# A change to a kernel

A Trainium2 kernel in Tile. Each change is traced through the code before it is run; then its result is given, and at the end why.

## The inputs

From the reference program:

~~~python
D_MODEL = 1024
BATCH = 1
SEQ = 256
DEPTH = 2
GRID_W = 64
CTX_LEN = 256
N_GROUPS = 4
GROUP_W = D_MODEL // 4
MIX_W = 4 * GROUP_W
SUB_W = GROUP_W // N_GROUPS
CHUNK = 128
POOL_WINDOWS = (2, 4, 8, 16)
MLA_HEADS = 4
QK_NOPE = 64
QK_ROPE = 32
V_HEAD = 64
QK_HEAD = QK_NOPE + QK_ROPE
Q_LORA = 3 * D_MODEL // 16
KV_LORA = D_MODEL // 8
ROPE_BASE = 10000.0
Q_BLOCK = 128
D_FF = 7 * D_MODEL // 2
N_EXPERTS = 8
TOP_K = 2
N_ADA = 6
EPS = 1e-6
N_DENSE = (DEPTH + 1) // 2
N_MOE = DEPTH // 2
OFF_A = 0
OFF_B = OFF_A + 2 * GROUP_W
OFF_CQ = OFF_B + GROUP_W
OFF_CKV = OFF_CQ + Q_LORA
OFF_CKR = OFF_CKV + KV_LORA
OFF_D = OFF_CKR + QK_ROPE
IN_W = OFF_D + GROUP_W
kernel_name = 'hybrid_parallel_groups_dit_block'
_drawn_inputs = setup_inputs
def setup_inputs(seed: int = 0) -> dict:
    key = jax.random.key(seed)
    ks = iter(jax.random.split(key, 40))
    def nrm(shape, scale):
        return jax.random.normal(next(ks), shape, jnp.float32) * scale
    def gain(shape, noise=0.02):
        return 1.0 + nrm(shape, noise)
    D = D_MODEL
    return {
        'x': nrm((BATCH, SEQ, D), 1.0),
        'c': nrm((BATCH, D), 1.0),
        'ctx': nrm((BATCH, CTX_LEN, D), 1.0),
        'c_ctx': nrm((D,), 1.0),
        'ada_w': nrm((DEPTH, D, N_ADA * D), 0.5 * D ** -0.5),
        'ada_b': nrm((DEPTH, N_ADA * D), 0.02),
        'norm1_g': gain((DEPTH, D)),
        'w_in': nrm((DEPTH, D, IN_W), D ** -0.5),
        'gmlp_norm_g': gain((DEPTH, GROUP_W)),
        'spatial_w': nrm((DEPTH, N_GROUPS, CHUNK, CHUNK), CHUNK ** -0.5),
        'spatial_b': gain((DEPTH, N_GROUPS, CHUNK)),
        'pool_w': nrm((DEPTH, N_GROUPS, SUB_W, SUB_W), SUB_W ** -0.5),
        'pool_scale': gain((DEPTH, GROUP_W), 0.1),
        'q_norm_g': gain((DEPTH, Q_LORA)),
        'w_uq': nrm((DEPTH, Q_LORA, MLA_HEADS * QK_HEAD), Q_LORA ** -0.5),
        'kv_norm_g': gain((DEPTH, KV_LORA)),
        'w_ukv': nrm((DEPTH, KV_LORA, MLA_HEADS * (QK_NOPE + V_HEAD)), KV_LORA ** -0.5),
        'qk_q_g': gain((DEPTH, QK_HEAD)),
        'qk_k_g': gain((DEPTH, QK_HEAD)),
        'fourier_w': nrm((DEPTH, GROUP_W, GROUP_W), GROUP_W ** -0.5),
        'w_out': nrm((DEPTH, MIX_W, D), MIX_W ** -0.5),
        'norm2_g': gain((DEPTH, D)),
        'ffn_w_gate': nrm((N_DENSE, D, D_FF), D ** -0.5),
        'ffn_w_up': nrm((N_DENSE, D, D_FF), D ** -0.5),
        'ffn_w_down': nrm((N_DENSE, D_FF, D), D_FF ** -0.5),
        'router_w': nrm((N_MOE, D, N_EXPERTS), D ** -0.5),
        'moe_w_gate': nrm((N_MOE, N_EXPERTS, D, D_FF), D ** -0.5),
        'moe_w_up': nrm((N_MOE, N_EXPERTS, D, D_FF), D ** -0.5),
        'moe_w_down': nrm((N_MOE, N_EXPERTS, D_FF, D), D_FF ** -0.5),
    }
def setup_inputs(seed=0):
    import zlib
    import numpy as np
    out = dict(_drawn_inputs(seed))
    spreads = {}
    factors = {'ctx': 5.045,
     'norm1_g': 4.306,
     'gmlp_norm_g': 8.0,
     'spatial_b': 8.0,
     'pool_scale': 2.672,
     'q_norm_g': 8.0,
     'kv_norm_g': 8.0,
     'qk_q_g': 8.0,
     'qk_k_g': 8.0,
     'norm2_g': 3.465}
    for name, (base, spread) in spreads.items():
        noise = np.random.default_rng([zlib.crc32(name.encode()), seed]).standard_normal(out[name].shape)
        drawn = base * np.exp(spread * noise) if base else spread * noise
        out[name] = jnp.asarray(drawn.astype(out[name].dtype))
    for name, factor in factors.items():
        out[name] = (out[name] * factor).astype(out[name].dtype)
    return out
~~~

## The kernel

This version passes the check below. Parts that the changes do not touch are left out, as marked.

~~~python
from contextlib import ExitStack
import numpy as np
import concourse.bass as bass
import concourse.bacc as bacc
import concourse.tile as tile
from concourse import mybir
from concourse.bass_utils import run_bass_kernel_spmd
F32 = mybir.dt.float32
F32R = mybir.dt.float32r
I32 = mybir.dt.int32
AF = mybir.ActivationFunctionType
ALU = mybir.AluOpType
AX = mybir.AxisListType
PSUM = bass.MemoryType.PSUM
D = 1024
T = 256
KT = 8
FF = 3584
NCH = 14
NE = 8
EPS = 1e-6
SCALE = 96 ** -0.5
_o = 0
CST = {}
# ... lines 25 to 28 left out
NCST = _o
_o = 0
PRS = {}
# ... lines 32 to 34 left out
NPRS = _o
_o = 0
PRB = {}
# ... lines 38 to 41 left out
NPRB = _o
def _consts():
    c = np.zeros((128, NCST), np.float32)
    def put(n, a):
        c[:, CST[n][0]:CST[n][1]] = a
# ... lines 47 to 60 left out
    col = np.tile(np.arange(64, dtype=np.float32), 4)
# ... lines 62 to 69 left out
    ic = np.zeros((2, 128, 256), np.float32)
    for g, w in enumerate((2, 4, 8, 16)):
        lo = np.clip(t - w // 2, 0, 256)
        hi = np.clip(t - w // 2 + w, 0, 256)
# ... lines 74 to 79 left out
def _pt(v):
    return v.reshape(-1, 128).T
def _layout(i):
# ... lines 83 to 87 left out
    for l in range(2):
        s = np.zeros((128, NPRS), np.float32)
        b = np.zeros((128, NPRB), np.float32)
        def ps(n, v):
            s[:, PRS[n][0]:PRS[n][0] + v.shape[1]] = v
        def pb(n, v):
            b[:v.shape[0], PRB[n][0]:PRB[n][0] + v.shape[1]] = v
# ... lines 95 to 128 left out
        for u in range(5):
            c5 = cat[:, :, u]
            if u < 3:
                wi[u] = c5.reshape(8, 128, 2, 128).transpose(1, 2, 0, 3).reshape(128, 2048)
            else:
                wi[u] = c5.transpose(1, 0, 2).reshape(128, 2048)
        a[f"win{l}"] = wi
        a[f"wcq{l}"] = w[:, 768:896].reshape(8, 128, 128).transpose(1, 0, 2).reshape(128, 1024)
        w = i["w_out"][l]
        if l == 0:
            w = w.reshape(8, 128, 4, 2, 128).transpose(2, 1, 3, 0, 4)
        else:
            w = w.reshape(4, 2, 128, 1024)[[3, 0, 1, 2]].transpose(0, 2, 1, 3)
        a[f"wout{l}"] = w.reshape(4, 128, 2048)
    a["ada0"] = i["ada_w"][0].reshape(8, 128, 24, 256).transpose(2, 1, 0, 3).reshape(24, 128, 2048)
    a["ada1"] = i["ada_w"][1].T.reshape(24, 2, 128, 1024).transpose(0, 2, 1, 3).reshape(24, 128, 2048)
    def units(g, u, d, fm):
        n = g.shape[0]
        o = np.empty((n, NCH, 3, 128, 2048), np.float32)
        for q, w in enumerate((g, u)):
            if fm:
                w = w.reshape(n, 8, 128, NCH, 2, 128).transpose(0, 3, 2, 4, 1, 5)
            else:
                w = w.reshape(n, 8, 128, NCH, 256).transpose(0, 3, 2, 1, 4)
            o[:, :, q] = w.reshape(n, NCH, 128, 2048)
        o[:, :, 2] = d.reshape(n, NCH, 2, 128, 1024).transpose(0, 1, 3, 2, 4).reshape(n, NCH, 128, 2048)
        return o.reshape(n * NCH * 3, 128, 2048)
    a["ffn"] = units(i["ffn_w_gate"], i["ffn_w_up"], i["ffn_w_down"], True)
    a["moe"] = units(i["moe_w_gate"][0], i["moe_w_up"][0], i["moe_w_down"][0], False)
    return {k: np.ascontiguousarray(v, dtype=np.float32) for k, v in a.items()}
MARKS = []
def MARK(nc, label):
    MARKS.append((nc.next_id(), label))
def build(tc, I, out):
    nc = tc.nc
    V, S, G, PE = nc.vector, nc.scalar, nc.gpsimd, nc.tensor
    mark = MARK
    def pool(name, side=None, **kw):
        if kw.get("space") != bass.MemoryType.DRAM:
            kw["reuse_waits"] = "tile"
        st = ExitStack()
        return st.enter_context(tc.tile_pool(name=name, side=side, **kw)), st.close
    per, per_close = pool("per", bufs=1, side="left")
# ... lines 172 to 174 left out
    def weights(name, nraw, nw):
        wps.append((*pool(name, bufs=2, side="left"), nraw, nw))
    def ring(kind):
        i = 2 if kind == "raw" else 3
        n = turns[kind] % sum(w[i] for w in wps)
        turns[kind] += 1
        for w in wps:
            if n < w[i]:
                return w[0], w[i]
            n -= w[i]
    more = []
    def raw_unit(src, n=2048):
        turns["unit"] += 1
        i = turns["unit"] % (len(more) + sum(w[2] for w in wps))
        if i < len(more):
            r = more[i]()
            if isinstance(r, list):
                for k, h in enumerate(r):
                    nc.sync.dma_start(h, src[:, k * 1024:k * 1024 + 1024])
                return r
        else:
            wp, bufs = ring("raw")
            r = wp.tile([128, n], F32, tag="raw", bufs=bufs, name="raw")
        nc.sync.dma_start(r, src)
        return r
    def split(r):
        wp, bufs = ring("split")
        hi = wp.tile([128, 1024], F32R, tag="wh", bufs=bufs, name="wh")
        S.activation(hi, r, AF.Copy)
        lo = wp.tile([128, 1024], F32R, tag="wl", bufs=bufs, name="wl")
        V.tensor_tensor(out=lo, in0=r, in1=hi.bitcast(F32), op=ALU.subtract)
        return hi, lo
    def halves(src, n=2048):
        r = raw_unit(src, n)
        return [split(h) for h in (r if isinstance(r, list) else [r[:, a:a + 1024] for a in range(0, n, 1024)])]
    def mm3(o, wh, wl, rh, rl, start, stop, **kw):
        PE.matmul(o, wh, rh, start=start, stop=False, **kw)
        PE.matmul(o, wh, rl, start=False, stop=False, **kw)
        PE.matmul(o, wl, rh, start=False, stop=stop, **kw)
    def hilo(hi, lo, src):
        S.activation(hi, src, AF.Copy)
        V.tensor_tensor(out=lo, in0=src, in1=hi.bitcast(F32), op=ALU.subtract)
    cst = per.tile([128, NCST], F32, name="cst")
    def C(n, a=0, b=None):
        lo, hi = CST[n]
        return cst[:, lo + a:hi if b is None else lo + b]
    cT = per.tile([128, 8, 2], F32, name="cT")
    xs = [per.tile([128, 8, 256], F32, name=f"x{s}") for s in range(2)]
    prs = [per.tile([128, NPRS], F32, name=f"prs{l}") for l in range(2)]
    prb = [None, None]
    early = CST["tri"][0]
    nc.sync.dma_start(cT, I["cT"])
    nc.sync.dma_start(cst[:, :early], I["cst"][:, :early])
    nc.sync.dma_start(prs[0], I["prs0"])
    def load_prb(l):
        prb[l] = per.tile([128, NPRB], F32, tag="prb", name=f"prb{l}")
        nc.sync.dma_start(prb[l], I[f"prb{l}"])
    def ps_(l, n, a=0, w=1):
        return prs[l][:, PRS[n][0] + a:PRS[n][0] + a + w]
    def pb_(l, n):
        return prb[l][:, PRB[n][0]:PRB[n][1]]
    ident = C("ident")
    ones = C("ones")
    ada = [per.tile([128, 48, 2], F32, name=f"ada{l}") for l in range(2)]
    c32 = per.tile([128, 8, 32], F32, name="c32")
    V.memset(c32, 0.0)
    S.activation(c32[:, :, 0:2], cT, AF.Silu)
    def adav(l, j, kt, s):
        return ada[l][:, j * 8 + kt, s:s + 1]
    a8, a8_close = pool("a8", bufs=7, side="right")
    tp, tp_close, tq_close = {}, None, None
    NB = {}
    def temps(name, **bufs):
        nonlocal tp_close, tq_close
        if tp_close is not None:
            tp_close()
            tq_close()
        tq, tq_close = pool(name + "q", bufs=1, side="right")
        tm, tp_close = pool(name, bufs=1, side="right")
        NB.update(bufs)
        tp.update({k: tq if k in ("t1", "t2") else tm for k in bufs})
    def t8(name, dt=F32R, shape=(128, 8, 256)):
        return a8.tile(list(shape), dt, tag="a8", name=name)
    def tt(tag, name, shape, dt=F32):
        return tp[tag].tile(list(shape), dt, tag=tag, bufs=NB[tag], name=name)
    def t4(name, shape=(128, 4, 256)):
        return tt("t4", name, shape)
    def t3(name):
        return tt("t3", name, (128, 2, 4, 96))
    def t2(name, shape=(128, 2, 256), dt=F32):
        return tt("t2", name, shape, dt)
    def t1(name, shape=(128, 256)):
        return tt("t1", name, shape)
    def ta(name, shape=(128, 256)):
        return tt("ta", name, shape)
    def tb(name, shape=(128, 512)):
        return TB(name, shape)
    adaw = {}
    aw = None
    def ada0_load(u, slot8):
        if not slot8:
            return raw_unit(I["ada0"][u]) if u < 20 else ada_raw(I["ada0"][u])
        r = aw if u > 7 else t8("adaw", F32, (128, 2048))
        nc.sync.dma_start(r, I["ada0"][u])
        return r
    def ada0_unit(u):
        mark(nc, f'ada0 {u}')
        r = adaw[u] if u in adaw else ada0_load(u, u % 2 == 0 and u < 20)
        ps = PS() if u < 8 else PW()
        for kt in range(8):
            j = kt % 4
            PE.matmul(ps[32 * j:32 * j + 32, :256], c32[:, kt, :], r[:, kt * 256:kt * 256 + 256],
                      start=kt < 4, stop=kt >= 4, tile_position=(0, 32 * j))
        sb = t1("adasb")
        S.activation(sb, ps[:, :256], AF.Copy)
        for m in range(2):
            PE.matmul(ps[:, 256 + 2 * m:258 + 2 * m], sb[:, m * 128:m * 128 + 128], C("sel", 0, 2), start=True, stop=True)
        V.tensor_tensor(out=ada[0][:, 2 * u:2 * u + 2, :], in0=ps[:, 256:260].rearrange("p (m i) -> p m i", m=2),
                        in1=ps_(0, "adab", 2 * u, 2)[:, :, None].to_broadcast([128, 2, 2]), op=ALU.add)
    def rstd(ss, n, dim):
        ms = sm.tile([128, 8], F32, tag="ms", name="ms")
        V.tensor_scalar(ms[:, :n], ss, 1.0 / dim, EPS, op0=ALU.mult, op1=ALU.add)
        r = sm.tile([128, 8], F32, tag="rs", bufs=12, name="rs")
        G.tensor_tensor(out=r[:, :n], in0=ms[:, :n], in1=C("neghalf", 0, n), op=ALU.pow)
        return r
    def stats(*ss):
        mark(nc, f'stats {ss}')
        n = len(ss)
        ps = PS()
        for kt in range(8):
            j = kt % 4
            for i, s in enumerate(ss):
                sq = t1("sq")
                S.activation(sq, xs[s][:, kt], AF.Square)
                PE.matmul(ps[32 * j:32 * j + 32, i * 256:i * 256 + 256], ones.to_broadcast([128, 32]), sq, start=kt < 4 and i == 0,
                          stop=kt >= 4 and i == n - 1, tile_position=(0, 32 * j), skip_group_check=True)
        sb = t2("ssb", (128, 512))
        S.activation(sb[:, :n * 256], ps[:, :n * 256], AF.Copy)
        pt = PS()
        for t in range(2 * n):
            PE.matmul(pt[:, t:t + 1], sb[:, t * 128:t * 128 + 128], C("sel", 0, 1), start=True, stop=True)
        r = rstd(pt[:, :2 * n], 2 * n, D)
        R = []
        for i in range(n):
            pr = PS()
            for t in range(2):
                PE.transpose(pr[:, t * 128:t * 128 + 128], r[:, 2 * i + t:2 * i + t + 1].to_broadcast([128, 128]), ident)
            R.append(tt("R", "R", (128, 256)))
            S.activation(R[i], pr[:, :256], AF.Copy)
        return R if n > 1 else R[0]
    def modulate(l, n, jsh, jsc, s, R, kts, hi, lo=None):
        mark(nc, f'mod {l}{n}{s}')
        a, w = kts[0], len(kts)
        g = sm.tile([128, 8], F32, tag="gs", bufs=6, name="gs")
        V.scalar_tensor_tensor(g[:, :w], ada[l][:, jsc * 8 + a:jsc * 8 + a + w, s], 1.0, ps_(l, n, a, w), op0=ALU.add,
                               op1=ALU.mult)
        for i, kt in enumerate(kts):
            t_ = t1("nm")
            V.scalar_tensor_tensor(t_, xs[s][:, kt], g[:, i:i + 1], R, op0=ALU.mult, op1=ALU.mult)
            sh = adav(l, jsh, kt, s)
            S.activation(hi[:, kt], t_, AF.Identity, bias=sh)
            if lo is not None:
                V.scalar_tensor_tensor(lo[:, kt], t_, sh, hi[:, kt].bitcast(F32), op0=ALU.add, op1=ALU.subtract)
    ALL = list(range(8))
    def fm(w, xhl, n=256, kts=range(8), ps=None):
        mark(nc, 'fm')
        ps = PW() if ps is None else ps
        last = len(xhl) - 1
        for kt in kts:
            a = slice(kt * 128, kt * 128 + 128)
            for i, (xh, xl) in enumerate(xhl):
                mm3(ps[:, i * n:i * n + n], w[0][:, a], w[1][:, a], xh[:, kt], xl[:, kt], kt == 0 and i == 0,
                    kt == 7 and i == last, skip_group_check=True)
        return ps
    def tm(ws, xhl):
        mark(nc, 'tm')
        pss = [PW() for _ in xhl]
        for hf in range(2):
            for (xh, xl), ps in zip(xhl, pss):
                for k in range(4):
                    kt = 4 * hf + k
                    a = slice(k * 256, k * 256 + 256)
                    for t in range(2):
                        q = slice(t * 128, t * 128 + 128)
                        mm3(ps[:, t * 256:t * 256 + 256], xh[:, kt, q], xl[:, kt, q], ws[hf][0][:, a], ws[hf][1][:, a],
                            kt == 0 and t == 0, kt == 7 and t == 1, skip_group_check=True)
        return pss
    class St:
        pass
    def kv_in(l, st, ps_ckv, ps_g1, c0):
        mark(nc, 'kv_in')
        st.ckvg = ta("ckvg")
# ... lines 367 to 381 left out
    def q_in1(l, st, ps_g1, c0):
        mark(nc, 'q_in1')
        st.cq1s = ta("cq1s", (64, 256))
        S.activation(st.cq1s, ps_g1[:64, c0:c0 + 256], AF.Square)
        st.cq1g = ta("cq1g", (64, 256))
        V.tensor_scalar(st.cq1g, ps_g1[:64, c0:c0 + 256], ps_(l, "qg", 1)[:64], None, op0=ALU.mult)
    def q_in0(l, st, ps_cq, c0):
        mark(nc, 'q_in0')
        sq = ta("cq0s")
        S.activation(sq, ps_cq[:, c0:c0 + 256], AF.Square)
        st.cq0g = ta("cq0g")
        S.activation(st.cq0g, ps_cq[:, c0:c0 + 256], AF.Copy, scale=ps_(l, "qg", 0))
        ss = PS()
        for t in range(2):
            PE.matmul(ss[:, t:t + 1], sq[:, t * 128:t * 128 + 128], ones, start=True, stop=False)
            PE.matmul(ss[:, t:t + 1], st.cq1s[:, t * 128:t * 128 + 128], ones[:64], start=False, stop=True)
        st.qr = rstd(ss[:, :2], 2, 192)
    def headnorm(z, g, rope):
# ... lines 400 to 402 left out
        ss = sm.tile([128, 8], F32, tag="hss", name="hss")
# ... lines 404 to 421 left out
    def head_t(z, name, scale=1.0):
        dst = t4(name, (96, 4, 256))
        for h2 in range(2):
            ps = PS()
            pv = ps.rearrange("p (h t) -> p h t", h=2)
            for h in range(2):
                for t in range(2):
                    PE.transpose(pv[:96, h, t * 128:t * 128 + 128], z[:, t, 2 * h2 + h, :], ident)
            S.activation(dst[:, 2 * h2:2 * h2 + 2, :], pv[:96], AF.Copy, scale=scale)
        return dst
    def kv_up(l, st, rope):
        mark(nc, 'kv_up')
        r, k = st.kr, st.k
        st.v = tt("v", "v", (128, 2, 256))
        for t in range(2):
            ps = PS()
            PE.matmul(ps, st.ckvg[:, t * 128:t * 128 + 128], pb_(l, "wukv"), start=True, stop=True)
            S.activation(k[:, t, :, :64], ps[:, :256].rearrange("p (h d) -> p h d", h=4), AF.Copy,
                         scale=r[:, t:t + 1])
            V.tensor_scalar(st.v[:, t, :], ps[:, 256:], r[:, t:t + 1], None, op0=ALU.mult)
        headnorm(k, pb_(l, "gk"), rope)
        st.kT = head_t(k, "kT")
    def q_up(l, st, rope):
        mark(nc, 'q_up')
        r = st.qr
        q = t3("q")
        for t in range(2):
            ps = PS()
            PE.matmul(ps[:, :384], st.cq0g[:, t * 128:t * 128 + 128], pb_(l, "wuq0"), start=True, stop=False)
            PE.matmul(ps[:, :384], st.cq1g[:, t * 128:t * 128 + 128], pb_(l, "wuq1")[:64], start=False, stop=True)
            S.activation(q[:, t].rearrange("p h d -> p (h d)"), ps[:, :384], AF.Copy, scale=r[:, t:t + 1])
        headnorm(q, pb_(l, "gq"), rope)
        st.qT = head_t(q, "qT", SCALE)
    def attend(st, keys):
        nk = 2 * len(keys)
        pts = {}
        def soft(h, t):
            mark(nc, 'attend')
            sc = PSC()
            for i, ks in enumerate(keys):
                PE.matmul(sc[:, i * 256:i * 256 + 256], st.qT[:, h, t * 128:t * 128 + 128], ks.kT[:, h, :],
                          start=True, stop=True)
            m = sm.tile([128, 3], F32, tag="mx", bufs=6, name="mx")
            V.tensor_reduce(out=m[:, 0:1], in_=sc[:, :nk * 128], axis=AX.X, op=ALU.max, negate=True)
            p = tb("p")
            S.activation(p[:, :nk * 128], sc[:, :nk * 128], AF.Exp, bias=m[:, 0:1], accum_out=m[:, 1:2])
            V.reciprocal(m[:, 2:3], m[:, 1:2])
            V.tensor_scalar(p[:, :nk * 128], p[:, :nk * 128], m[:, 2:3], None, op0=ALU.mult)
            tr = PTR()
            for k in range(nk):
                PE.transpose(tr[:, k * 128:k * 128 + 128], p[:, k * 128:k * 128 + 128], ident)
            pts[h] = tb("pt", (128, 4, 128))
            S.activation(pts[h][:, :nk], tr.rearrange("p (k q) -> p k q", k=4)[:, :nk], AF.Copy)
        def mix(pr, t):
            mark(nc, 'attend')
            o = PTR()
            for k in range(nk):
                v = keys[k // 2].v
                for j in range(2):
                    h = 2 * pr + j
                    PE.matmul(o[64 * j:64 * j + 64, :128], v[:, k % 2, h * 64:h * 64 + 64], pts[h][:, k, :],
                              start=k == 0, stop=k == nk - 1, tile_position=(0, 64 * j))
            q = slice(t * 128, t * 128 + 128)
            hilo(st.mh[:, 4 + pr, q], st.ml[:, 4 + pr, q], o[:, :128])
        steps = []
        for pr in range(2):
            for t in range(2):
                steps.append(lambda pr=pr, t=t: soft(2 * pr, t))
                steps.append(lambda pr=pr, t=t: (soft(2 * pr + 1, t), mix(pr, t)))
        return steps
    def merge(a, b):
        i = j = 0
        while i < len(a) or j < len(b):
            if j >= len(b) or (i < len(a) and i * len(b) <= j * len(a)):
                a[i]()
                i += 1
            else:
                b[j]()
                j += 1
    def gate_mix(l, st):
        mark(nc, 'gate_mix')
        ss = sm.tile([128, 2], F32, tag="vss", name="vss")
# ... lines 504 to 523 left out
    def pool_mix(l, st):
        mark(nc, 'pool_mix')
        z = st.z
        inv = C("invc").rearrange("p (b t) -> p b t", b=2)
        s2 = t2("s2", (128, 2, 272))
        s4 = t2("s4", (128, 2, 272))
        s8 = s2[:, 1]
        V.tensor_tensor(out=s2[:, :, 1:272], in0=z[:, :, 0:271], in1=z[:, :, 1:272], op=ALU.add)
        V.tensor_tensor(out=s4[:, :, 2:271], in0=s2[:, :, 1:270], in1=s2[:, :, 3:272], op=ALU.add)
        d = t2("df")
        V.tensor_tensor(out=d[:64, 0], in0=s2[:64, 0, 8:264], in1=inv[:64, 0], op=ALU.mult)
        V.tensor_tensor(out=d[64:, 0], in0=s4[64:, 0, 8:264], in1=inv[64:, 0], op=ALU.mult)
# ... lines 536 to 541 left out
        for b in range(2):
            ps = PS()
            PE.matmul(ps[:, :256], wpl[:, b, :], d[:, b], start=True, stop=True)
            sc = ps_(l, "pscale", b)
            S.activation(st.mh[:, 2 + b], ps[:, :256], AF.Copy, scale=sc)
            V.scalar_tensor_tensor(st.ml[:, 2 + b], ps[:, :256], sc, st.mh[:, 2 + b].bitcast(F32), op0=ALU.mult,
                                   op1=ALU.subtract)
    def fourier_in(st, pz):
        zd = st.zd = t2("zd")
        z0 = t1("z0")
        S.activation(z0, pz[:, :256], AF.Copy)
        V.tensor_tensor(out=zd[:, 0], in0=z0, in1=pz[:, 256:], op=ALU.add)
        V.tensor_tensor(out=zd[:, 1], in0=z0, in1=pz[:, 256:], op=ALU.subtract)
    def fourier_mix(l, st):
        mark(nc, 'fourier')
        cs = C("cs256").rearrange("p (t f) -> p t f", t=2)
        y = t2("fy")
        for b in range(2):
            ps = PS()
            for t in range(2):
                PE.matmul(ps[:, t * 256:t * 256 + 256], st.zd[:, t, b * 128:b * 128 + 128], cs[:, t, :], start=True, stop=True)
            a = t2("fa", (128, 2, 128, 2))
            S.activation(a, ps.rearrange("p (r c j) -> p c j r", r=2, c=2), AF.Copy)
            p2 = PS()
            PE.matmul(p2[:, :256], C("c64"), a[:, 0].rearrange("p j r -> p (j r)"), start=True, stop=False)
            PE.matmul(p2[:, :256], C("s64"), a[:, 1].rearrange("p j r -> p (j r)"), start=False, stop=True)
            V.tensor_copy(y[:, b], p2[:, :256])
        wf = pb_(l, "wf").rearrange("p (k d) -> p k d", k=2)
        for b in range(2):
            ps = PS()
            for k in range(2):
                PE.matmul(ps[:, :256], wf[:, k, b * 128:b * 128 + 128], y[:, k], start=k == 0, stop=k == 1)
            hilo(st.mh[:, 6 + b], st.ml[:, 6 + b], ps[:, :256])
    def wout(l, s, st):
        def step(u):
            mark(nc, f'wout {l}{s}')
            for m, w in enumerate(halves(I[f"wout{l}"][u])):
                d = 2 * u + m
                ps = PW()
                for kt in KORD:
                    a = slice(kt * 128, kt * 128 + 128)
                    mm3(ps[:, :256], w[0][:, a], w[1][:, a], st.mh[:, kt], st.ml[:, kt], kt == KORD[0], kt == KORD[-1])
                x = xs[s][:, d]
                V.scalar_tensor_tensor(x, ps[:, :256], adav(l, 2, d, s), x, op0=ALU.mult, op1=ALU.add)
        return [lambda u=u: step(u) for u in range(4)]
    KORD = [6, 7, 0, 1, 2, 3, 4, 5]
    def u_out(st, b, ps, c0):
        mark(nc, 'u_out')
        if b == 0:
            st.u = t2("u")
        S.activation(st.u[:, b], ps[:, c0:c0 + 256], AF.Gelu_apprx_tanh)
    def v_out(st, ps):
        mark(nc, 'v_out')
        st.va = t2("va")
        S.activation(st.va.rearrange("p t f -> p (t f)"), ps, AF.Gelu_apprx_tanh)
    def z_out(st, b, ps, c0):
        mark(nc, 'z_out')
        if b == 0:
            st.z = t2("z", (128, 2, 272))
            V.memset(st.z[:, :, 0:8], 0.0)
            V.memset(st.z[:, :, 264:272], 0.0)
        V.tensor_copy(st.z[:, b, 8:264], ps[:, c0:c0 + 256])
    def new_mix(st):
        st.mh, st.ml = t8("mh"), t8("ml")
    NPRE = 3
    temps("tp0", t4=3, t3=3, t2=8, t1=4, ta=6, tb=3, v=2, R=2)
    TB = lambda name, shape: tt("tb", name, shape)
    weights("w0", 3, 3)
    pb, pb_close = pool("pb", bufs=2, space=PSUM)
    pq, pq_close = pool("pq0", bufs=1, space=PSUM)
    PB = lambda: pb.tile([128, 512], F32, tag="b", name="b")
    turn = [0]
    def PS():
        turn[0] += 1
        return PB() if turn[0] % 5 > 2 else pq.tile([128, 512], F32, tag="b0", bufs=3, name="b0")
    PSC = PTR = lambda: PS()
    PW = lambda: pq.tile([128, 512], F32, tag="w", bufs=3, name="w")
    x_, c_ = St(), St()
    for s in (0, 1):
        nc.sync.dma_start(xs[s], I["xT"][s])
    for u in (0, 4):
        adaw[u] = ada0_load(u, True)
    rw0 = t8("rw0", F32, (128, 2048))
    nc.sync.dma_start(rw0, I["win0"][0])
    adaw[1] = ada0_load(1, True)
    for u in (5, 2, 6):
        adaw[u] = ada0_load(u, False)
    R = stats(0, 1)
    ada0_unit(0)
    ada0_unit(4)
    xhl = [(t8("xh0"), t8("xl0")), (t8("xh1"), t8("xl1"))]
    for a in range(4):
        if a:
            ada0_unit(a)
            ada0_unit(4 + a)
        for s in (1, 0):
            modulate(0, "n1g", 0, 1, s, R[s], [2 * a, 2 * a + 1], *xhl[s])
        if a == 0:
            ws = [split(rw0[:, 0:1024]), split(rw0[:, 1024:2048])]
            pckv, pg1 = PW(), PW()
        fm(ws[0], xhl, kts=[2 * a, 2 * a + 1], ps=pckv)
        fm(ws[1], xhl, kts=[2 * a, 2 * a + 1], ps=pg1)
    nc.sync.dma_start(cst[:, early:], I["cst"][:, early:])
    load_prb(0)
    def w0_u():
        for b, w in enumerate(halves(I["win0"][1])):
            ps = fm(w, xhl)
            u_out(x_, b, ps, 0)
            u_out(c_, b, ps, 256)
    def w0_v():
        pv = tm(halves(I["win0"][3]), xhl)
        v_out(x_, pv[0])
        v_out(c_, pv[1])
    def w0_z():
        pz = [fm(w, xhl) for w in halves(I["win0"][2])]
        for st, c0 in ((x_, 0), (c_, 256)):
            for b in range(2):
                z_out(st, b, pz[b], c0)
    def w0_d():
        pd = tm(halves(I["win0"][4]), xhl)
        fourier_in(x_, pd[0])
        fourier_in(c_, pd[1])
    kv_in(0, c_, pckv, pg1, 256)
    kv_in(0, x_, pckv, pg1, 0)
    kv_up(0, c_, False)
    for st, c0 in ((x_, 0), (c_, 256)):
        q_in1(0, st, pg1, c0)
    pcq = fm(halves(I["wcq0"], 1024)[0], xhl)
    kv_up(0, x_, True)
    q_in0(0, x_, pcq, 0)
    q_in0(0, c_, pcq, 256)
    q_up(0, x_, True)
    aw = t8("aw", F32, (128, 2048))
    new_mix(x_)
    ada0s = lambda *us: lambda: [ada0_unit(u) for u in us]
    merge(attend(x_, [x_, c_]),
          [w0_u, ada0s(8, 9), w0_v, ada0s(10, 11), lambda: gate_mix(0, x_), w0_d, ada0s(12, 13),
           lambda: fourier_mix(0, x_), w0_z, ada0s(14, 15), lambda: pool_mix(0, x_), ada0s(16, 17, 18, 19)])
    new_mix(c_)
    q_up(0, c_, False)
    merge([lambda: fourier_mix(0, c_), lambda: gate_mix(0, c_), lambda: pool_mix(0, c_)] + wout(0, 0, x_),
          attend(c_, [c_]))
    fhl = (t8("fh"), t8("fl"))
    modulate(0, "n2g", 3, 4, 0, stats(0), ALL, *fhl)
    for f in wout(0, 1, c_):
        f()
    PS = PB
    pq_close()
    temps("tp1", t4=3, t3=2, t2=6, t1=3, ta=5, v=2, R=1)
    rx, rx_close = pool("rx", bufs=1, side="left")
    def ada_raw(src):
        r = rx.tile([128, 2048], F32, tag="rx", bufs=1, name="rx")
        nc.sync.dma_start(r, src)
        return r
    nc.sync.dma_start(prs[1], I["prs1"])
    pq, pq_close = pool("pq1", bufs=1, space=PSUM)
    PW = lambda: pq.tile([128, 512], F32, tag="gu", bufs=2, name="gu")
    fp, fp_close = pool("fp", bufs=2, side="right")
    cb = t8("cb", F32, (128, 2, 1024))
    def cast_c():
        for i in range(2):
            for k4 in range(2):
                ps = PS()
                for k in range(4):
                    PE.transpose(ps[:, k * 128:k * 128 + 128],
                                 c32[:, k4 * 4 + k, i:i + 1].to_broadcast([128, 128]), ident)
                S.activation(cb[:, i, k4 * 512:k4 * 512 + 512], ps, AF.Copy)
    def ada1_unit(u):
        mark(nc, f'ada1 {u}')
        r = (raw_unit if u > 15 else ada_raw)(I["ada1"][u]).rearrange("p (m k) -> p m k", m=2)
        n = 2 if u < 8 else 1
        for m in range(2):
            for i in range(n):
                j = r[:, m] if n == 1 else t4("junk", (128, 1024))
                V.scalar_tensor_tensor(j, r[:, m], 1.0, cb[:, i], op0=ALU.mult, op1=ALU.mult,
                                       accum_out=ada[1][:, 2 * u + m, i:i + 1])
        a = ada[1][:, 2 * u:2 * u + 2, :n]
        V.tensor_tensor(out=a, in0=a, in1=ps_(1, "adab", 2 * u, 2)[:, :, None].to_broadcast([128, 2, n]), op=ALU.add)
    def ffn(s, fhl, extra):
        fh, fl = fhl
        acc = [pq.tile([128, 512], F32, tag=f"acc{i}", name=f"acc{i}") for i in range(4)]
        def down(c, hh, hl):
            mark(nc, f'fdown {c}')
            for m, wd in enumerate(halves(I["ffn"][3 * c + 2])):
                for d in range(8):
                    a = slice(d * 128, d * 128 + 128)
                    o = acc[d // 2][:, (d % 2) * 256:(d % 2) * 256 + 256]
                    last = c == NCH - 1 and m == 1
                    first = c == 0 and m == 0 and d % 2 == 0
                    mm3(o, wd[0][:, a], wd[1][:, a], hh[m], hl[m], first, last and d % 2 == 1,
                        skip_group_check=True)
        prev = None
        for c in range(NCH):
            for f in extra.get(c, []):
                f()
            mark(nc, f'ffn {s} {c}')
            rg = raw_unit(I["ffn"][3 * c])
            mark(nc, f'ffn {s} {c}')
            ru = raw_unit(I["ffn"][3 * c + 1])
            hh, hl = [], []
            for m in range(2):
                ps = pq.tile([128, 512], F32, tag="gu", bufs=2, name="gu")
                for q, r in enumerate((rg, ru)):
                    w = split(r[:, m * 1024:m * 1024 + 1024])
                    for kt in range(8):
                        a = slice(kt * 128, kt * 128 + 128)
                        mm3(ps[:, q * 256:q * 256 + 256], w[0][:, a], w[1][:, a], fh[:, kt], fl[:, kt], kt == 0, kt == 7)
                g = fp.tile([128, 256], F32, tag="sg", name="sg")
                S.activation(g, ps[:, :256], AF.Silu)
                V.tensor_tensor(out=g, in0=g, in1=ps[:, 256:], op=ALU.mult)
                hh.append(fp.tile([128, 256], F32R, tag="hh", bufs=3, name="hh"))
                hl.append(fp.tile([128, 256], F32R, tag="hl", bufs=3, name="hl"))
# ... lines 754 to 763 left out
    def norm2_c():
        fc.extend((t8("fh"), t8("fl")))
        modulate(0, "n2g", 3, 4, 1, stats(1), ALL, *fc)
    ex0 = {c: [] for c in range(NCH)}
    ex0[2].append(norm2_c)
    ex0[0].append(cast_c)
    for u in range(4):
        ex0[1 + u].append(lambda u=u: ada0_unit(20 + u))
    for u in range(8):
        ex0[3 + u].append(lambda u=u: ada1_unit(u))
    ffn(0, fhl, ex0)
    load_prb(1)
    x1, c1 = St(), St()
    xhl = []
    def l1_norm():
        xhl.append((t8("xh"), t8("xl")))
        modulate(1, "n1g", 0, 1, 0, stats(0), ALL, *xhl[0])
    def l1_kv():
        new_mix(x1)
        ws = halves(I["win1"][0])
        pckv, pg1 = fm(ws[0], xhl), fm(ws[1], xhl)
        kv_in(1, x1, pckv, pg1, 0)
        q_in1(1, x1, pg1, 0)
        kv_up(1, x1, True)
    def l1_q():
        pcq = fm(halves(I["wcq1"], 1024)[0], xhl)
        q_in0(1, x1, pcq, 0)
        q_up(1, x1, True)
    def l1_f():
        fourier_in(x1, tm(halves(I["win1"][4]), xhl)[0])
        fourier_mix(1, x1)
    def l1_u():
        for b, w in enumerate(halves(I["win1"][1])):
            u_out(x1, b, fm(w, xhl), 0)
    def l1_v():
        v_out(x1, tm(halves(I["win1"][3]), xhl)[0])
        gate_mix(1, x1)
    def l1_z():
        for b, w in enumerate(halves(I["win1"][2])):
            z_out(x1, b, fm(w, xhl), 0)
        pool_mix(1, x1)
# ... lines 805 to 807 left out
    for u in range(8, 24):
        ex1[u - 10 if u > 15 else u - 8].append(lambda u=u: ada1_unit(u))
    ffn(1, tuple(fc), ex1)
    fp_close()
# ... lines 812 to 815 left out
    TB = lambda name, shape: te.tile(list(shape), F32, tag="tb", name=name)
    pq, pq_close = pool("pq2", bufs=1, space=PSUM)
    turn = [0]
    PSC = lambda: pq.tile([128, 512], F32, tag="s", bufs=2, name="s")
    PTR = lambda: pq.tile([128, 512], F32, tag="t", bufs=2, name="t")
    def PS():
        turn[0] += 1
        return PSC() if turn[0] % 2 else PTR()
    chain = PS
    fturn = [0]
    def fill():
        fturn[0] += 1
        i = fturn[0] % 4
        return pq.tile([128, 512], F32, tag=f"acc{i}", name=f"acc{i}")
    PW = fill
    def filler(f):
        def run():
            nonlocal PS
            PS = fill
            f()
            PS = chain
        return run
    chl = [tuple(t8(n, F32R, (128, 8, 258)) for n in ("xh", "xl"))]
    mark(nc, 'mod c')
    ch, cl = chl[0]
    gc = sm.tile([128, 8], F32, tag="gc", bufs=1, name="gc")
    V.scalar_tensor_tensor(gc, ada[1][:, 8:16, 1], 1.0, ps_(1, "n1g", 0, 8), op0=ALU.add, op1=ALU.mult)
    hilo(ch[:, :, 256:258], cl[:, :, 256:258], ada[1][:, 0:8, 1:2].to_broadcast([128, 8, 2]))
    for kt in range(8):
# ... lines 845 to 851 left out
    PW = chain
    pg1, pckv = fm(ws[1], chl, 258), fm(ws[0], chl, 258)
    PW = fill
    cc = [t1("cc") for _ in range(2)]
    for b, (ps, a, z) in enumerate(((pckv, 0, 128), (pg1, 64, 96))):
        V.tensor_tensor(out=cc[b][a:z], in0=ps[a:z, :256], in1=Rc[a:z], op=ALU.mult)
        V.tensor_scalar(cc[b][a:z], cc[b][a:z], ps[a:z, 256:257], None, op0=ALU.add)
    kv_in(1, c1, *cc, 0)
    filler(l1_u)()
    kv_up(1, c1, False)
    filler(l1_v)()
    filler(l1_z)()
    wacc = []
    wraw = {}
    def wout1(u, m, kt):
        mark(nc, 'wout1')
        if not wacc:
            wacc.extend(pq.tile([128, 512], F32, tag=f"acc{i}", name=f"acc{i}") for i in range(4))
        if m == 0:
            wraw[u] = raw_unit(I["wout1"][u])
        w = split(wraw[u][:, m * 1024:m * 1024 + 1024])
        for d in range(8):
            a = slice(d * 128, d * 128 + 128)
            mm3(wacc[d // 2][:, (d % 2) * 256:(d % 2) * 256 + 256], w[0][:, a], w[1][:, a], x1.mh[:, kt],
                x1.ml[:, kt], kt == 6 and d % 2 == 0, kt == 5 and d % 2 == 1, skip_group_check=True)
    def masks(gm, slots):
        for t in range(2):
            for i, sl in enumerate(slots):
                j = V.tensor_scalar(gm[:, t, i], C("iota"), sl[t], None, op0=ALU.is_equal)
        return j.ins
    g2 = sm.tile([128, 8], F32, tag="g2", bufs=1, name="g2")
    V.scalar_tensor_tensor(g2, ada[1][:, 32:40, 0], 1.0, ps_(1, "n2g", 0, 8), op0=ALU.add, op1=ALU.mult)
    rw = pb_(1, "rw").rearrange("p (k e) -> p k e", k=8)
    V.tensor_tensor(out=c32[:, :, 0:8], in0=rw, in1=g2[:, :, None].to_broadcast([128, 8, 8]), op=ALU.mult)
    shrow = [prb[1][:, k4 * 512:k4 * 512 + 512] for k4 in range(2)]
    for k4 in range(2):
        ps = fill()
# ... lines 889 to 891 left out
    ps = fill()
    for kt in range(8):
        PE.matmul(ps[:, 0:8], adav(1, 3, kt, 0).to_broadcast([128, 128]), rw[:, kt], start=kt == 0, stop=kt == 7)
    shl = sm.tile([128, 8], F32, tag="shl", bufs=1, name="shl")
    V.tensor_copy(shl, ps[:, 0:8])
    spares = [t8("spare", F32, (128, 2048)) for _ in range(NPRE)]
    old = lambda: xs[1].rearrange("p k t -> p (k t)")
    old2 = lambda: prb[1][:, 1024:3072]
    old3 = lambda: [C("cs256", 0, 1024), prb[1][:, 0:1024]]
    first = {}
    for i in range(NPRE + 1):
        first[i] = old() if i == 2 else spares[i - (i > 2)]
        nc.sync.dma_start(first[i], I["moe"][i])
    merge(attend(x1, [x1, c1]), [lambda u=u, m=m, k=k: wout1(u, m, k) for u, m, k in
                                 ((0, 0, 6), (0, 1, 7), (1, 0, 0), (1, 1, 1), (2, 0, 2), (2, 1, 3), (3, 0, 4))])
    wout1(3, 1, 5)
    PW = PS
# ... lines 909 to 911 left out
    mark(nc, 'router')
    hT = t8("hT", F32)
    NHT, HP = 3, 1
    ps = PS()
    for d in range(8):
# ... lines 917 to 924 left out
        o = ps[32 * j:32 * j + 32]
        PE.matmul(o[:, :256], ones.to_broadcast([128, 32]), sq, start=d < 4, stop=False, tile_position=(0, 32 * j),
                  skip_group_check=True)
        PE.matmul(o[:, 256:], c32[:, d, :], x, start=False, stop=d >= 4, tile_position=(0, 32 * j),
                  skip_group_check=True)
    sb = t2("ssb", (128, 512))
    sbi = S.activation(sb, ps, AF.Copy).ins
    ps = PS()
    for t in range(2):
        PE.matmul(ps[:, t:t + 1], sb[:, t * 128:t * 128 + 128], C("sel", 0, 1), start=True, stop=True)
    R = rstd(ps[:, :2], 2, D)
# ... lines 936 to 942 left out
    rt = sm.tile([128, 2, 24], F32, bufs=1, name="rt")
    L = sm.tile([128, 2, 8], F32, tag="L", bufs=1, name="L")
# ... lines 945 to 955 left out
    sel, gate, slot = rt[:, :, 0:8], rt[:, :, 8:16], rt[:, :, 16:24]
    selr = sm.tile([128, 2, 8], F32, tag="selr", bufs=1, name="selr")
    V.tensor_reduce(out=sel, in_=gt, axis=AX.X, op=ALU.add)
    V.tensor_scalar(selr, sel, 1.5, None, op0=ALU.is_lt)
    pp = PS()
    PE.matmul(pp[:, 0:16], C("tri"), selr.rearrange("p t e -> p (t e)"), start=True, stop=False)
    PE.matmul(pp[:, 8:16], ones.to_broadcast([128, 128]), selr[:, 0], start=False, stop=True)
    V.tensor_scalar(slot, selr, -1e4, 1e4, op0=ALU.mult, op1=ALU.add)
    V.tensor_tensor(out=slot, in0=slot, in1=pp[:, :16].rearrange("p (t e) -> p t e", t=2), op=ALU.add)
    gm0 = t2("gm", (128, 2, 2, 128), F32R)
    last_mask = masks(gm0, [[slot[:, t, e:e + 1] for t in range(2)] for e in range(2)])
    ht = [t8("ht", F32R, (128, 2, 1024)) for _ in range(2)]
    for t in range(2):
        for k4 in range(2):
# ... lines 970 to 972 left out
            a = slice(k4 * 512, k4 * 512 + 512)
            h = t2("h", (128, 512))
            if t == HP:
                S.activation(h, ps, AF.Copy, scale=R[:, t:t + 1])
                G.tensor_tensor(out=h, in0=h, in1=shrow[k4], op=ALU.add)
            else:
                V.scalar_tensor_tensor(h, ps, R[:, t:t + 1], shrow[k4], op0=ALU.mult, op1=ALU.add)
            S.activation(ht[0][:, t, a], h, AF.Copy)
            V.tensor_tensor(out=ht[1][:, t, a], in0=h, in1=ht[0][:, t, a].bitcast(F32), op=ALU.subtract)
    with tc.issue_after(last_mask):
        mxl = sm.tile([128, 2, 4], F32, tag="mxl", bufs=1, name="mxl")
# ... lines 984 to 990 left out
        cnt = sm.tile([128, 2], F32, tag="cnt", bufs=1, name="cnt")
        cnti = sm.tile([128, 2], I32, tag="cnti", bufs=1, name="cnti")
# ... lines 993 to 1001 left out
    def PS():
        turn[0] += 1
        return pq.tile([128, 512], F32, tag="b" if turn[0] % 2 else "tr", bufs=2, name="b")
    def prep(experts, gm=None):
        mark(nc, 'prep')
        n = len(experts)
        sts = [St() for _ in experts]
        if gm is None:
            gm = t2("gm", (128, 2, n, 128), F32R)
            masks(gm, [sl for sl, _ in experts])
        tok = [t8(f"e{p}", F32R, (128, 8, n, 128)) for p in range(2)]
        for k2 in range(4):
            for p in range(2):
# ... lines 1015 to 1021 left out
                if p == 0:
                    S.activation(o, ps[:, :n * 256], AF.Copy)
                else:
                    V.tensor_copy(o, ps[:, :n * 256])
        for i, st in enumerate(sts):
            st.e = [t[:, :, i] for t in tok]
        gT = t2("gT", (128, n, 256), F32R)
        for i, (st, (_, gates)) in enumerate(zip(sts, experts)):
            st.gT = gT[:, i]
            st.g = sm.tile([128, 1], F32, tag="sg", name="sg")
# ... lines 1032 to 1040 left out
    def moe_unit(i):
        if not isinstance(i, int):
            return halves(I["moe"][bass.ds(i, 1)].rearrange("a p f -> p (a f)"))
        if i in first:
            r = first[i]
            return [split(r[:, a:a + 1024]) for a in (0, 1024)]
        return halves(I["moe"][i])
    def swiglu(st, base, extra, last=False):
        eh, el = st.e
        yd = [pq.tile([128, 512], F32, tag=f"yd{i}", name=f"yd{i}") for i in range(2)]
        def down(c, g):
            mark(nc, f'edown {c}')
            pt = pq.tile([128, 512], F32, tag="tr", bufs=2, name="tr")
            for m in range(2):
                PE.transpose(pt[:, m * 128:m * 128 + 128], g[:, m * 128:m * 128 + 128], ident)
            hhl = t2("hhl", (128, 2, 256), F32R)
            hh, hl = hhl[:, 0], hhl[:, 1]
            hilo(hh, hl, pt[:, :256])
            i = base(c * 3 + 2)
            if last and c == NCH - 1:
                wp, bufs = ring("raw")
                rl = wp.tile([128, 2048], F32, tag="raw", bufs=bufs, name="raw")
                wds = []
                for m in range(2):
                    a = slice(m * 1024, m * 1024 + 1024)
                    nc.sync.dma_start(rl[:, a], I["moe"][i][:, a])
                    wds.append(split(rl[:, a]))
            else:
                wds = moe_unit(i)
            mq = [(m, q) for m in range(2) for q in range(2)]
            for m, q in mq if c < NCH - 1 else sorted(mq, key=lambda i: i[1]):
                wd = wds[m]
                a = slice(q * 512, q * 512 + 512)
                h = slice(m * 128, m * 128 + 128)
                mm3(yd[q], hh[:, h], hl[:, h], wd[0][:, a], wd[1][:, a], c == 0 and m == 0, c == NCH - 1 and m == 1)
        prev = None
        for c in range(NCH):
# ... lines 1078 to 1080 left out
            ps = pq.tile([128, 512], F32, tag="gu", bufs=2, name="gu")
            for q in range(2):
                for hf, w in enumerate(moe_unit(base(c * 3 + q))):
                    for k in range(4):
                        kt = 4 * hf + k
# ... lines 1086 to 1093 left out
        down(NCH - 1, prev)
        st.y = t8("y", F32R, (128, 2, 1024))
        for q in range(2):
            a = slice(q * 512, q * 512 + 512)
            S.activation(st.y[:, 0, a], yd[q], AF.Copy, scale=st.g)
            V.scalar_tensor_tensor(st.y[:, 1, a], yd[q], st.g, st.y[:, 0, a].bitcast(F32), op0=ALU.mult, op1=ALU.subtract)
    def scatter(st, last=False):
        mark(nc, 'scatter')
        for d2 in range(4):
# ... lines 1103 to 1112 left out
            if last:
                a = slice(2 * d2, 2 * d2 + 2)
                nc.sync.dma_start(out[:, a], xs[0][:, a])
    sts = {}
    def prep_e(*es, gm=None):
        ss = prep([([slot[:, t, e:e + 1] for t in range(2)], [gate[:, t, e:e + 1] for t in range(2)]) for e in es], gm)
        sts.update(zip(es, ss))
    prep_e(0, 1, gm=gm0)
    for e in range(NE):
        extra = {}
        if e:
            extra[1] = [lambda: scatter(sts[e - 1])]
        if e % 2 and e + 1 < NE:
            extra[9] = [lambda: prep_e(e + 1, e + 2)]
        more[:] = [old] + [lambda r=r: r for r in spares[:NPRE if e == 0 else 1]] + [old2, old3]
        if e == 0:
            turns["unit"] = len(more) - 1
            turns["split"] = turns["raw"] = 0
        swiglu(sts[e], lambda i: e * NCH * 3 + i, extra, e == NE - 1)
    scatter(sts[NE - 1], True)
    over = nc.values_load(cnti[0:1, 0:1], min_val=0, max_val=256)
    with tc.If(over > 128):
        rr = sm.tile([128, 8, 4], F32, tag="rr", bufs=1, name="rr")
# ... lines 1136 to 1138 left out
        rd = dr.tile([8, 128, 4], F32, name="rd")
        nc.sync.dma_start(rd.rearrange("e p c -> p e c"), rr)
        with tc.For_i(0, NE, 1) as ei:
            re = sm.tile([128, 4], F32, tag="re", bufs=2, name="re")
            nc.sync.dma_start(re, rd[bass.ds(ei, 1)].rearrange("a p c -> p (a c)"))
            st, = prep([([re[:, 0:1], re[:, 1:2]], [re[:, 2:3], re[:, 3:4]])])
            swiglu(st, lambda i: ei * (NCH * 3) + i, {})
            scatter(st)
        nc.sync.dma_start(out, xs[0])
    dr_close()
    pq_close()
# ... lines 1150 to 1155 left out
def kernel(**inputs):
    inputs = {k: np.asarray(v) for k, v in inputs.items()}
    arrays = _layout(inputs)
    nc = bacc.Bacc("TRN2", target_bir_lowering=False, num_devices=1)
    I = {}
    for k, a in arrays.items():
        I[k] = nc.dram_tensor(f"in_{k}", a.shape, F32, kind="ExternalInput").ap()
    out = nc.dram_tensor("out_0", (128, 8, 256), F32, kind="ExternalOutput").ap()
# ... lines 1164 to 1169 left out
~~~

## The check

Each version is built for the chip and then run in the instruction-level simulator with its race detector on. The run must end, and the outputs must be finite and agree with the reference within bounds. A version can fail by a data race, a semaphore race, a deadlock, NaN or inf, wrong values, a read of memory that it has not written, or a refusal by the build. The simulator fills memory that was never written with NaN and refuses most reads of bytes that still belong to an earlier tile. Tile gives a tile its slot at its first write; tiles of one tag take their slots in the order in which the code first writes them, while other ready work may be reordered; a deadlock over slots is found when the kernel is built.

## Change 1, to the kernel above

~~~diff
--- before.py
+++ after.py
@@ -271,19 +271,27 @@
         return TB(name, shape)
     adaw = {}
     aw = None
-    def ada0_load(u, slot8):
-        if not slot8:
-            return raw_unit(I["ada0"][u]) if u < 20 else ada_raw(I["ada0"][u])
-        r = aw if u > 7 else t8("adaw", F32, (128, 2048))
-        nc.sync.dma_start(r, I["ada0"][u])
-        return r
+    def ada0_load(u, tiles=None):
+        if tiles is None:
+            if u < 20:
+                tiles = [raw_unit(I["ada0"][u])] if u < 8 or u % 2 else [aw]
+            else:
+                tiles = [ada_raw(I["ada0"][u])]
+            load = u > 7 and u < 20 and u % 2 == 0
+        else:
+            load = True
+        n = 2048 // len(tiles)
+        if load:
+            for i, t in enumerate(tiles):
+                nc.sync.dma_start(t, I["ada0"][u][:, i * n:i * n + n])
+        return [t[:, a:a + 256] for t in tiles for a in range(0, n, 256)]
     def ada0_unit(u):
         mark(nc, f'ada0 {u}')
-        r = adaw[u] if u in adaw else ada0_load(u, u % 2 == 0 and u < 20)
+        r = adaw[u] if u in adaw else ada0_load(u)
         ps = PS() if u < 8 else PW()
         for kt in range(8):
             j = kt % 4
-            PE.matmul(ps[32 * j:32 * j + 32, :256], c32[:, kt, :], r[:, kt * 256:kt * 256 + 256],
+            PE.matmul(ps[32 * j:32 * j + 32, :256], c32[:, kt, :], r[kt],
                       start=kt < 4, stop=kt >= 4, tile_position=(0, 32 * j))
         sb = t1("adasb")
         S.activation(sb, ps[:, :256], AF.Copy)
@@ -619,13 +627,16 @@
     x_, c_ = St(), St()
     for s in (0, 1):
         nc.sync.dma_start(xs[s], I["xT"][s])
-    for u in (0, 4):
-        adaw[u] = ada0_load(u, True)
+    big = lambda: [t8("adaw", F32, (128, 2048))]
+    adaw[0] = ada0_load(0, big())
+    adaw[4] = ada0_load(4, big())
     rw0 = t8("rw0", F32, (128, 2048))
     nc.sync.dma_start(rw0, I["win0"][0])
-    adaw[1] = ada0_load(1, True)
+    adaw[1] = ada0_load(1, [t4("adaw", (128, 1024)) for _ in range(2)])
     for u in (5, 2, 6):
-        adaw[u] = ada0_load(u, False)
+        adaw[u] = ada0_load(u)
+    adaw[3] = ada0_load(3, [t2("adaw", (128, 512)) for _ in range(4)])
+    adaw[7] = ada0_load(7, [tt(k, "adaw", (128, 512)) for k in ("v", "v", "tb", "tb")])
     R = stats(0, 1)
     ada0_unit(0)
     ada0_unit(4)
~~~

### Trace

1. The diff, in order.
 - Hunk 1 rewrites `ada0_load`. It takes a list of tiles or picks its own, issues one DMA per tile when `load` is true, and returns eight 256-column slices instead of one tile.
 - Hunk 1 also makes `ada0_unit` call `ada0_load(u)` and give the matmul `r[kt]`.
 - Hunk 2 loads units 0 and 4 into `a8` slots through `big()`, and unit 1 into two `t4` tiles of (128, 1024).
 - Hunk 2 keeps units 5, 2, 6 on `raw_unit`. It preloads unit 3 into four `t2` tiles of (128, 512) and unit 7 into two `v` and two `tb` tiles of (128, 512).
 - No PSUM tag is altered, and no semaphore is written by hand.

2. Are the slices right? `n = 2048 // len(tiles)`.
 - One tile: n = 2048, a = 0, 256, ..., 1792, which is eight slices, and `r[kt]` is columns kt·256 to kt·256+256, as before.
 - Two tiles (unit 1): n = 1024. The DMAs copy source columns 0:1024 and 1024:2048. Four slices come from each tile, so `r[5]` is tile 1 columns 256:512, source columns 1280:1536, which is 5·256.
 - Four tiles (units 3 and 7): n = 512. Tile i gets i·512 to i·512+512, with two slices each. `r[0]` is tile 0 at 0, `r[3]` is tile 1 at 256 (source 768), and `r[7]` is tile 3 at 256 (source 1792).
 The comprehension's order, `for t in tiles for a in range(0, n, 256)`, has the tile as its outer loop, so kt order holds.

3. Which units are loaded, and exactly once?
 - u = 0, 4, 1, 3, 7 pass tiles, so `load = True` and the DMAs run.
 - u = 5, 2, 6 give `[raw_unit(...)]` because `u < 8`. `raw_unit` issues its own `nc.sync.dma_start(r, src)`, and `load` is `u > 7 and ...`, which is false.
 - u = 9, 11, ..., 19 take `u % 2`, so `raw_unit` runs and `load` is false.
 - u = 8, 10, ..., 18 take `[aw]` and `load` is true, so one full DMA into `aw` runs, as the old code did.
 - u = 20 to 23 take `ada_raw`, which loads by itself, and `u < 20` makes `load` false.
 Every matmul operand therefore has a writer.

4. Can `raw_unit` return a list here, which would nest inside `tiles`? A list comes only from `more[i]()`. `more = []` is filled only in the expert loop, after every ada0 unit, so `i < len(more)` with length 0 is false. A plain [128, 2048] tile is returned, and slicing it is legal.

5. Names. `aw` is `None` until `aw = t8("aw", ...)`, which precedes the merge that runs `ada0s(8, 9)`; the closure reads it at the call. `t4`, `t2` and `tt` need `tp` and `NB`. `temps("tp0", t4=3, t3=3, t2=8, t1=4, ta=6, tb=3, v=2, R=2)` comes before the loads and holds the keys `t4`, `t2`, `v`, `tb`. The argument order `tt(tag, name, shape)` matches the call. `ada_raw` is defined before units 20 to 23 run.

6. Do the shapes fit the tags? `t4` is otherwise (96, 4, 256), 4096 B per partition, and the new tile is 1024·4 = 4096 B. `t2` is up to (128, 2, 272), 2176 B, and the new tile is 2048 B. `v` is (128, 2, 256), 2048 B, equal. `tb` is (128, 512) for `p`, equal. Slots are sized to the largest tile of the tag, so no pool grows.

7. The `a8` tag has 7 slots. First writes are now adaw0, adaw4, rw0, then xh1/xl1 and xh0/xl0, which makes seven, so none waits. Before, adaw1 made eight, and one had to take a released slot. Next come `aw`, `mh` and `ml`, while the four xh/xl tiles still live. Units 0 and 4 are done before the a loop, and rw0 is split at a = 0. That gives three slots for three tiles. `new_mix(c_)` follows as before, with the same live set.

8. Question: can the `t2` tiles starve `stats`? Unit 3's four tiles take 4 of 8 slots. `stats(0, 1)` then writes one `ssb`, making 5. `modulate` uses `nm` (t1) and sm tiles; `fm` uses weights and PSUM; `ada0_unit` uses `adasb` from t1. So at most 5 of 8 are taken until `ada0_unit(3)` at a = 3. The later t2 users (`u`, `va`, `zd`, `z` and others) come after the loop. No producer of the units' operands needs a t2 slot beyond that, so there is no cycle.

9. The same question for `v`, `tb` and `t4`.
 - `v`: both slots hold unit 7 until `ada0_unit(7)`, called as `ada0_unit(4 + a)` with a = 3. The first `st.v` is in `kv_up(0, c_, False)`, after the loop. Nothing unit 7 needs depends on `st.v`.
 - `tb`: 2 of 3 slots; the first `p` is in `attend`, later.
 - `t4`: 2 of 3 slots until `ada0_unit(1)` at a = 1; the first `kT` is in `kv_up`. The body of `kv_in` is left out in part, but it is called after the loop.
 The next writers wait for the tensor reads through Tile's own dependencies.

10. The sync queue. Could a DMA waiting for a slot stand in front of one that the release needs? All preloads are first uses: 2 in `t4`, 4 in `t2`, 2 in `v`, 2 in `tb`, 3 in `raw` (`weights("w0", 3, 3)` gives 3), and 3 in `a8`. None waits. The next DMAs are the rest of `cst`, `prb0` and later weights; raw slots free after units 5, 2, 6, whose operands are all issued earlier. The old waits of units 3 and 7 for a raw slot are gone, which removes pressure.

11. Ring counts. `turns["raw"]` and `turns["unit"]` are each two lower from here on. With only w0 the modulo picks the same pool whatever the count. When a further pool is added in lines left out, raw tiles may start at a shifted place, but each tile still takes a slot by release. At e = 0, `turns["unit"]`, `turns["split"]` and `turns["raw"]` are reset, so the expert pairing with `first` is unchanged. `ffn` holds `rg` and `ru`, two consecutive turns. No closing fault appears, though the later pools' sizes are unseen.

12. Engine legality. The matmul's moving operand is still fp32 SBUF, [128, 256] at unit step, starting at partition 0, at offsets that are multiples of 1024 B. The output is 32 partitions at 32·j, and the flags are unchanged. DMA destinations are whole 128-partition SBUF tiles. The number of `PS()` calls does not change, so the bank turns stay the same. More DMAs raise completions, each tracked by Tile.

13. Does anything read old data? Unit 3's slices are read at a = 3, long before any second t2 owner of those slots could be written, and that owner waits for the matmuls. `aw` reloads are ordered behind the previous unit's matmuls by Tile's tracking of the same tile, as the one-tile DMA was before.

14. Weighing. No fault was found. The riskiest new access is unit 7 in both `v` slots and two `tb` slots; it closes because `ada0_unit(4 + a)` at a = 3 precedes `kv_up(0, c_, False)`, the first other writer of `v`. The small remaining doubt is the shift of the raw ring in the later, unseen pools. The forecast is a pass.

Verdict before the run: it passes the check (chance of passing: 92 in 100).

### Result

The version passed the check.

## Why change 1 passed

A near version deadlocked:

~~~text
DeadlockException: Deadlock detected!
Tile ssb_177 (needed by I-178, InstActivation from kernel.py::320) is waiting for a slot of tag 't2' of pool 'tp0q' (bufs=8); all of that tag's slots are held by adaw_111, adaw_112, adaw_113, adaw_114, adaw_119, adaw_120, adaw_121, adaw_122.
Tile raw_610 (needed by I-611, InstDMACopy from kernel.py::198) is waiting for a slot of tag 'raw' (without tag= or offset=, a tile's tag is its name) of pool 'w0' (bufs=3); all of that tag's slots are held by raw_105, raw_107, raw_109.
Tile prb1_5568 (needed by I-5569, InstDMACopy from kernel.py::231) is waiting for a slot of tag 'prb' of pool 'per' (bufs=1); all of that tag's slots are held by prb0_525.
[cut]
~~~

From that version to this one:

~~~diff
--- before.py
+++ after.py
@@ -637,5 +637,5 @@
         adaw[u] = ada0_load(u)
     adaw[3] = ada0_load(3, [t2("adaw", (128, 512)) for _ in range(4)])
-    adaw[7] = ada0_load(7, [t2("adaw", (128, 512)) for _ in range(4)])
+    adaw[7] = ada0_load(7, [tt(k, "adaw", (128, 512)) for k in ("v", "v", "tb", "tb")])
     R = stats(0, 1)
     ada0_unit(0)
~~~

The risk lies in the `t2` tag, with `t2=8` in `temps("tp0", ...)`. `stats(0, 1)` must take one `t2` slot for `ssb`, while a preloaded unit keeps its tiles until its own matmuls run, at a = 3. Here `adaw[3]` takes four of the eight, so `ssb` finds a fifth. `adaw[7]` goes to `("v", "v", "tb", "tb")`: both `v` slots and two of three `tb` slots. Their next users, `st.v` in `kv_up` and `p` in `attend`, come after that loop.

The near version put `adaw[7]` in four more `t2` tiles. The message says all eight slots were held by `adaw_111` to `adaw_114` and `adaw_119` to `adaw_122`, with `ssb_177` waiting. Units 3 and 7 free them only in `ada0_unit`, whose `PS()` tiles come after those of `stats` in the same `b0` tag. `pt` of `stats` is written only after `ssb`, so the units likely cannot pass it; the message is cut and does not print that link. `raw_610` and `prb1_5568` are listed as waiting too, likely downstream. The rule comes from the check's text (tiles of one tag are first written in code order) and from the message.

On a chip. No chip run of this version is shown, and a pass in the simulator leaves that open.

The trace in hindsight. The forecast was right, and step 8 decided it: 4 slots for unit 3 plus one `ssb` makes 5 of 8. Step 9 covers the other half, unit 7 in `v` and `tb`. Recounted: eight slices per unit; `a8` first writes are two `adaw`, `rw0` and four xh/xl, seven for 7 slots; three `raw` preloads for 3 slots; two fewer raw turns. Step 11 rested on pools in left-out lines, and step 9 partly on the `kv_in` body. The pass settles step 11's doubt about the shifted ring.

To carry over. When preloads borrow slots of a tag in Tile, add the borrowed slots still held to those that code before the release has to take from that tag and hold at the same time, and keep the sum within `bufs`.
